# A change to a kernel

A Trainium2 kernel in raw Bass. Each change is traced through the code before it is run; then its result is given, and at the end why.

## The inputs

From the reference program:

~~~python
D_MODEL = 1024
BATCH = 1
SEQ = 256
DEPTH = 1
DEC_BATCH = 8
DEC_SEQ = 16
PAST_LEN = 256
CHUNK = 64
S5_WIDTH = 512
S5_GROUP = 16
S5_GROUPS = S5_WIDTH // S5_GROUP
S5_STATE = 64
RET_HEADS = 4
RET_DK = 128
RET_DV = 256
RET_QK = RET_HEADS * RET_DK
RET_V = RET_HEADS * RET_DV
ROPE_BASE = 10000.0
MOE_GROUPS = 4
MOE_EXPERTS = 8
MOE_TOPK = 2
MOE_FF = 256
EPS = 1e-6
IN_SPLITS = (S5_WIDTH, RET_QK, RET_QK, RET_V, RET_V, D_MODEL, D_MODEL)
IN_WIDTH = S5_WIDTH + 2 * RET_QK + 2 * RET_V + 2 * D_MODEL
kernel_name = 'hybrid_s5_retention_hmoe_stream_step'
~~~

The reference program's inputs, by name, type and shape:

~~~text
x_prompt: float32 [1, 256, 1024]
x_sample: float32 [8, 16, 1024]
state_s5_re: float32 [1, 8, 32, 64]
state_s5_im: float32 [1, 8, 32, 64]
state_ret: float32 [1, 8, 4, 128, 256]
c_prompt: float32 [1, 1024]
c_sample: float32 [8, 1024]
w_ada: float32 [1, 1024, 6144]
b_ada: float32 [1, 6144]
norm1: float32 [1, 1024]
norm2: float32 [1, 1024]
w_in: float32 [1, 1024, 5632]
s5_a_re: float32 [1, 32, 64]
s5_a_im: float32 [1, 32, 64]
s5_log_dt: float32 [1, 32]
s5_b_re: float32 [1, 32, 64, 16]
s5_b_im: float32 [1, 32, 64, 16]
s5_c_re: float32 [1, 32, 16, 64]
s5_c_im: float32 [1, 32, 16, 64]
s5_d: float32 [1, 512]
s5_w_glu: float32 [1, 512, 512]
s5_b_glu: float32 [1, 512]
w_s5_out: float32 [1, 512, 1024]
w_ret_out: float32 [1, 1024, 1024]
w_out: float32 [1, 1024, 1024]
w_rg: float32 [1, 1024, 4]
b_rg: float32 [1, 4]
w_re: float32 [1, 4, 1024, 8]
b_re: float32 [1, 4, 8]
w1: float32 [1, 4, 8, 1024, 256]
w3: float32 [1, 4, 8, 1024, 256]
w2: float32 [1, 4, 8, 256, 1024]
final_norm: float32 [1024]
~~~

## The kernel

This version passes the check below. Parts that the changes do not touch are left out, as marked.

~~~python
import numpy as np
import concourse.bass as bass
from concourse import mybir
from contextlib import ExitStack
D = 1024
SEQ = 256
STREAMS = 8
FRAMES = 16
T = 3
NTOK = T * 128
KD = D // 128
S5W = 512
NST = 16
# ... lines 14 to 21 left out
NCOND = 1 + STREAMS
# ... lines 23 to 29 left out
LC = 4
NCH = NTOK // LC
NPC = SEQ // LC
V_DT, V_ARE, V_AIM, V_N1, V_N2, V_D, V_BG, V_BR = 0, 16, 32, 48, 56, 64, 68, 72
V_N = 73
C_ID, C_UP, C_ONE, C_IOTA, C_PAR, C_PAIR, C_REV, C_PT, C_HALF, C_NEG = 0, 128, 256, 384, 512, 544, 576, 608, 613, 616
# ... lines 36 to 38 left out
def shape_constants():
# ... lines 40 to 76 left out
    starts[:, NPC::FRAMES // LC] = 0.0
    rec = np.zeros((128, 2, T, META), f)
    for k in range(2):
        rec[:, k, :, 0] = p[:, None] + 128 * np.arange(T) - NO_ROW
        rec[:, k, :, 1] = rec[:, k, :, 0] + NTOK * k
    return {"c_keep": c, "c_spread": spread.reshape(128, -1), "c_ret": r, "c_mask": mask, "c_starts": starts,
            "c_rec": rec.reshape(128, -1)}
def build(nc, A):
    f32, i32, f32r = mybir.dt.float32, mybir.dt.int32, mybir.dt.float32r
    ALU, ACT, AX = mybir.AluOpType, mybir.ActivationFunctionType, mybir.AxisListType
    MUL, ADD, SUB = ALU.mult, ALU.add, ALU.subtract
    ctx = ExitStack()
    with ctx:
# ... lines 90 to 95 left out
               ctx.enter_context(nc.sbuf_tensor("working", [128, WORDS - WEIGHTS], f32))]
# ... lines 97 to 101 left out
        def at(off, *shape, dt=None):
            n = int(np.prod(shape))
            assert off + n <= WEIGHTS or WEIGHTS <= off and off + n <= WORDS, (off, shape)
            v = mem[0][:, off:off + n] if off < WEIGHTS else mem[1][:, off - WEIGHTS:off - WEIGHTS + n]
            if dt is not None:
                v = v.bitcast(dt)
            return shaped(v, *shape)
        def part_at(off, *shape):
            n = int(np.prod(shape))
            if (off, n) not in part_tensors:
                part_tensors[off, n] = nc.alloc_sbuf_tensor_at(f"parts{off}", [128, n], f32r, offset=base + 4 * off)
            return shaped(part_tensors[off, n][:, :], *shape)
        part_tensors = {}
        class Region:
            def __init__(self, start, end):
                self.next, self.end = start, end
            def __call__(self, *shape, dt=None):
                o = self.next
                self.next += int(np.prod(shape))
                assert self.next <= self.end, (self.next, self.end)
                return at(o, *shape, dt=dt)
        PANEL, RING = 4096, 5
        UP, DOWN = KD * 2 * FF, 2 * D
        assert WEIGHTS == 4 * (UP + DOWN)
# ... lines 126 to 134 stand in the diff
        stat = keep(64)
        rec = keep(2, T, META)
        wr = keep(KD, 36)
        B0 = (keep.next + 7) // 8 * 8
        W0 = B0 + 12288
        nT = at(B0, KD, NTOK)
# ... lines 141 to 148 left out
        rot = at(B0 + 9216, 2, NST, NCH)
        early = Region(RING * PANEL, WEIGHTS)
        zT = early(4, NTOK)
        bd = at(RING * PANEL, 2, NST, 32)
        ctraw = at(W0 + 4096, 2, NST, 16)
        hfin = early(2, NST, NCOND)
        h0 = early(2, NST, STREAMS)
        h0s = early(2, NST, STREAMS)
# ... lines 157 to 159 left out
        disc = modrow[:, 1, 0:14 * NST].rearrange("p (n s) -> p n s", n=14)
        al = modrow[:, 1, 224:384].rearrange("p (r s l) -> p r s l", r=2, s=NST)
        fm = modrow[:, 1, 384:512].rearrange("p (r s m) -> p r s m", r=2, s=NST)
        rc = at(WORDS - R_N, R_N)
        work = Region(W0, WORDS - R_N)
        U = work(NST, NCH)
        uT = at(W0, 4, NTOK)
        m4 = work(4, 4 * NCH)
        hb = work(2, 2, 4, NCH + 1)
        bst = at(4 * PANEL, 2, NST, LC, 32)
        bbpad = at(W0 + 1536, 2, NST, 32)
        bbraw = at(W0 + 2560, 2, NST, 16)
        ctmp = at(W0 + 1536, 2, NST, 5, 16)
        pq = work(2, NST, 5, 32)
        toep = work(NST, 128)
        rtmp = at(work.next - NST * 128, 2, NST, 32)
# ... lines 176 to 181 stand in the diff
        oT = uT
        W1 = W0 + 1536
        ret = Region(W1, WORDS - R_N)
        qT = ret(HEADS, NTOK)
        kT = ret(HEADS, NTOK)
        rtm = at(B0 + 9216, 4, T, HEADS, 64)
# ... lines 188 to 190 left out
        s0 = [s0a[:, 0], s0a[:, 1], at(2 * PANEL + 3072, 4, DV)]
        ada1_at = [ret.next, RING * PANEL + 2048]
        sT = ret(2, 512)
        kz = ret(2, 128)
        kd = ret(2, 128)
        kvo = ret(DV)
# ... lines 197 to 202 stand in the diff
        ogT = out(KD, NTOK)
        oThigh = part_at(out.next, 4, NTOK)
        n2r = at(B0 + 6144, T, D)
        sq2 = at(B0 + 9216, 512)
        first_rows = at(B0 + 9216, T, 128)
# ... lines 208 to 220 left out
        route.next = B0 + 4096
        rows2 = at(route.next, D)
        rows2_end = route.next + D
# ... lines 224 to 244 left out
        metao = route.next
# ... lines 246 to 283 left out
        n2_d = nc.dram_tensor("n2_rows", (NTOK, D), f32).ap()
        y_d = nc.dram_tensor("expert_rows", (2 * NTOK, D), f32).ap()
        y_quarters = y_d.rearrange("r (h d) -> (r h) d", h=QUARTERS)
        full = [sem(f"bank{i}_full") for i in range(8)]
        free = [sem(f"bank{i}_free") for i in range(8)]
        act_own, dve_own, pool_own = sem("act_own"), sem("dve_own"), sem("pool_own")
        panel_in = [sem(f"panel_in{i}") for i in range(RING + 1)]
# ... lines 291 to 297 stand in the diff
                 "xgT_ready h_done silu_ready hs_ready hTp_done hT_ready y_done y_copied gate_copied idx_copied x3_ready last_up last_down y_summed y3_ssq y3_ms "
                 "y3_rstd yout_ready hf_out kv_out s0_out0 s0_out1 s0_out2 n2_out  ").split()
        S = {n: sem(n) for n in names}
        tally = {}
        class Own:
            def __init__(self, eng, own):
                self.eng, self.own = eng, own
            def __call__(self, ins, ready=None, frees=None):
                if frees is not None:
                    b, n = turns[frees]
# ... lines 308 to 329 left out
        def multiplied(eng, name):
            b, n = turns[name]
            eng.wait_ge(full[b], n)
            return ps[b]
        def copied(eng, name):
            b, n = turns[name]
            eng.wait_ge(free[b], n)
# ... lines 337 to 346 left out
        def panel(key, kt, width):
            return at(place[panel_at[key]] * PANEL, kt, width)
        def panel_high(key, kt, width):
            return part_at(high_place[key] * PANEL, kt, width)
        def panel_low(key, kt, width):
            return part_at(place[panel_at[key]] * PANEL, kt, width)
# ... lines 353 to 355 left out
        def last_users(i, words=None):
            lo, hi = words or (place[i] * PANEL, (place[i] + 1) * PANEL)
            found = {}
            for j in range(i):
                for q in [place[j]] + ([high_place[panels[j]]] if panels[j] in high_place else []):
                    if q * PANEL < hi and (q + 1) * PANEL > lo:
                        found[q] = j
            return sorted(set(found.values()))
        def released(eng, key):
            if key[0] == "ada" and key[2] < 3:
                eng.wait_ge(S["ada_read"], key[2] + 1)
# ... lines 367 to 370 left out
        def high_place_free(eng, key):
            q = high_place[key]
            for j in last_users(panel_at[key], (q * PANEL, (q + 1) * PANEL)):
# ... lines 374 to 378 left out
        ident = const[:, C_ID:C_ID + 128]
        @block.tensor
        def _(pe):
            mm = nc.tensor.matmul
# ... lines 383 to 387 left out
            def ada_part(j):
# ... lines 389 to 392 left out
                for k in (2 * j, 2 * j + 1):
                    for c in range(4):
                        ins = mm(o[32 * c:32 * c + 32, :], condT[:, k, :],
                                 panel(("ada", 0, j), 2, 2048)[:, k % 2, 512 * c:512 * c + 512], start=k == 0, stop=k == KD - 1)
                if j < 3:
                    ins.then_inc(S["ada_read"], 1)
                else:
                    filled(ins, ("ada", 0))
            def ada_half(m, k):
# ... lines 402 to 409 left out
                for c in range(4):
                    ins = mm(o[32 * c:32 * c + 32, :], condT[:, k, :], at(at_ + 512 * c, 512), start=k == 0, stop=k == KD - 1)
                if k < KD - 1:
                    ins.then_inc(S["ada_read"], 1)
                else:
                    filled(ins, ("ada", m))
            def adaT(m, bank=None):
                copied(pe, ("ada", m))
                transposes(("adaT", m), [(128 * c, 128, 128, modrow[:, m, 128 * c:128 * c + 128]) for c in range(4)], bank)
            def split_gemm(name, key, t, high, low, kt, width=512, lo=0, ready=None):
# ... lines 420 to 423 left out
                for k in range(kt):
                    if ready and k % 2 == 0:
                        pe.wait_ge(S[ready], k // 2 + 1)
                    for n, (x, w) in enumerate(((high, whi), (high, wlo), (low, whi))):
                        ins = mm(o[:, :], x[:, k, 128 * t:128 * t + 128], w[:, k, lo:lo + 512],
# ... lines 429 to 431 left out
            def chan_gemm(name, wv, c, rhs, kt):
                o = turn(name)
                for k in range(kt):
                    ins = mm(o[:, 0:NTOK], wv[:, k, 128 * c:128 * c + 128], rhs[:, k, :], start=k == 0, stop=k == kt - 1)
# ... lines 436 to 442 left out
            def modulated(name, k):
                if k % 2 == 0:
                    pe.wait_ge(S[f"prompt_{name}"], k // 2 + 1)
                else:
                    copied(pe, (name, "P", k // 2))
                if k % 4 == 0:
                    copied(pe, (name, "S", k // 4))
# ... lines 450 to 454 left out
            for g in range(2):
                prompt_transposes("xT", x_in, g, 1 + g)
            ada_part(3)
            for g in range(2):
                stream_transposes("xT", x_in, g, 4 + g)
            for g in range(2, 4):
                prompt_transposes("xT", x_in, g, (3, 7)[g - 2])
            adaT(0, 6)
            panel_arrived(pe, ("in", 0))
            def chunk_inputs(a):
                copied(pe, ("u", a))
                copied(pe, ("BT", 2 * a))
                copied(pe, ("BT", 2 * a + 1))
                for r in range(2):
                    o = turn(("bu", a, r), 5 + r)
                    for q in range(4):
                        ins = mm(o[:, NCH * q:NCH * q + NCH], bt(4 * a + q, r), U[:, 4 * a + q, :], start=True, stop=True)
                    filled(ins, ("bu", a, r))
            def within_chunks(a):
# ... lines 474 to 483 stand in the diff
                        for m in range(LC):
                            ins = mm(o[32 * m:32 * m + 32, 128 * q + 32 * m:128 * q + 128], bd[:, r, i, :],
                                     pq[:, r, i, 0:LC - m, :].rearrange("p l c -> p (l c)"), start=False,
                                     stop=q == 3 and r == 1, skip_group_check=True)
                filled(ins, ("T", a))
            def y_sum(a):
                copied(pe, ("T", a))
                pe.wait_ge(S["h_ready"], a + 1)
                o = turn(("y", a), 4)
                for m in range(LC):
                    for n in range(3):
                        for q in range(4):
                            i = 4 * a + q
                            if n == 0:
                                w, v = toep[:, i, 32 * m:32 * m + 32], U[:, i, :]
                            else:
                                w, v = pq[:, n - 1, i, 1 + m, :], hb[:, a % 2, n - 1, q, 0:NCH]
                            ins = mm(o[32 * q:32 * q + 32, m:NTOK:LC], w, v, start=m == 0 and n == 0,
                                     stop=m == LC - 1 and n == 2, skip_group_check=True)
                filled(ins, ("y", a))
            def u_chunks(c, banks):
                wv = panel(("in", 0), KD, 512)
                o = [turn(("u", c + n), bank) for n, bank in enumerate(banks)]
                for k in range(KD):
                    if c == 0:
                        modulated("xT", k)
                    for n in range(2):
                        ins = mm(o[n][:, 0:NTOK], wv[:, k, 128 * (c + n):128 * (c + n) + 128], nT[:, k, :],
# ... lines 512 to 515 left out
            def b_transposes(first, last):
                pe.wait_ge(S["bst_ready"], 4)
# ... lines 518 to 531 left out
            def scores(h):
                copied(pe, ("qT", h))
                copied(pe, ("kT", h))
                o = turn(("s", h))
                mm(o[:, 0:256], kT[:, h, 0:128], qT[:, h, 0:256], start=True, stop=True)
                mm(o[:, 256:384], kT[:, h, 128:256], qT[:, h, 128:256], start=True, stop=True)
                filled(mm(o[:, 384:512], kT[:, h, 256:384], qT[:, h, 256:384], start=True, stop=True), ("s", h))
            for j in range(18):
                key = ("in", 1 + j // 3)
                split_gemm((*key, j % 3), key, j % 3, high1, nTlow, KD, ready="n1_split")
# ... lines 542 to 549 left out
                if j == 14:
                    pe.wait_ge(S["rope_done"], 2)
                    by_head(0, "qT")
                if j == 15:
                    pe.wait_ge(S["rope_done"], 4)
                    by_head(1, "kT")
            scores(0)
            pe.wait_ge(S["z_ready"], 4)
            pe.wait_ge(S["glu_in"], 16)
            for c in range(4):
                chan_gemm(("glu", c), at(ada1_at[1], 4, 512), c, zT, 4)
            def head(h):
# ... lines 562 to 583 left out
                for half in range(2):
                    n = 2 * h + half
                    pe.wait_ge(S[f"s0_in{n % 3}"], 16 * (n // 3 + 1))
                    for b in range(4):
                        b8 = 4 * half + b
                        j = 32 * (b8 // 2)
                        ins = mm(o[j:j + 32, 0:DV], qx[:, h, b8, :], s0[n % 3][:, b, :], start=False, stop=b8 == 7,
                                 skip_group_check=True)
# ... lines 592 to 800 left out
            for n, bank in enumerate(SUMS):
# ... lines 802 to 807 left out
                mm(ps[bank][:, :], lastoh[t], rows2[:, half], start=False, stop=True).then_inc(S["y_summed"], 1)
        @block.sync
        def _(sp):
# ... lines 811 to 815 left out
            def ada1_load(k):
                if k < 2:
                    multiplied(sp, ("y", 3))
                else:
                    sp.wait_ge(S["ada_read"], 3 + k - 1)
                n = ada1_place(k)
                sp.dma_start(at(ada1_at[n], 2048), half_panel(1, k)).then_inc(S[f"ada_in{n}"], 16)
            def glu_load():
                sp.wait_ge(S["ada_read"], 3 + KD - 1)
                sp.dma_start(at(ada1_at[1], 2048), A["p_glu"][0, :, :]).then_inc(S["glu_in"], 16)
            def ada2_load(k):
# ... lines 827 to 831 left out
                else:
                    sp.wait_ge(S["ada_read"], 3 + KD - 1 + k - 1)
                sp.dma_start(at(ada2_at[k % 2], 2048), half_panel(2, k)).then_inc(S[f"ada_in{k % 2}"], 16)
            for i, key in enumerate(panels):
                for j in last_users(i):
                    released(sp, panels[j])
                if key == ("in", 9):
                    sp.wait_ge(S["oT_ready"], 4)
                    sp.wait_ge(S["hf_out"], 16)
                if key == ("in", 2):
                    multiplied(sp, ("BT", 7))
                    sp.wait_ge(S["bd_ready"], 1)
# ... lines 844 to 846 left out
                sp.dma_start(at(place[i] * PANEL, PANEL), d).then_inc(panel_in[place[i]], 16)
                if key == ("in", 1):
                    sp.wait_ge(S["bst_ready"], 4)
# ... lines 850 to 901 left out
            for t in range(T):
                for g in range(2):
                    copied(sp, ("x2T", t, g))
# ... lines 905 to 918 left out
            for hf in range(2):
                to = wdown[:, 0].rearrange("p e (k h d) -> p (e k) h d", k=2, h=2)[:, :, hf, :]
                of = A["p_down"][PAIRS - 1, :, :, :].rearrange("p e (k h d) -> p (e k) h d", k=2, h=2)[:, :, hf, :]
                sp.dma_start(to, of).then_inc(S["last_down" if hf else "down_in0"], 16)
# ... lines 923 to 940 left out
        def _(act):
            run = Own(act, act_own)
            A_ = nc.scalar.activation
            cp = nc.scalar.copy
            act.dma_start(vecs[:, 0:V_N], A["vecs"]).then_inc(S["vecs_in"], 16)
# ... lines 946 to 949 left out
            run(A_(disc[:, 0, :], vecs[:, V_DT:V_DT + NST], ACT.Exp), "disc_exp")
            act.wait_ge(S["expin_ready"], 1)
            run(A_(disc[:, 2, :], disc[:, 1, :], ACT.Exp), "disc_exp")
            run(A_(disc[:, 1, :], disc[:, 1, :], ACT.Exp, scale=float(LC)), "disc_exp")
            act.wait_ge(S["ang_ready"], 1)
            run(A_(disc[:, 5, :], disc[:, 4, :], ACT.Sin), "disc_sin")
            run(A_(disc[:, 6, :], disc[:, 4, :], ACT.Sin, scale=0.5), "disc_sin")
            act.wait_ge(S["cond_in"], 16)
            run(A_(condT, condraw, ACT.Silu), "silu_c")
            def compact(dst, src, ready):
                for par in range(2):
                    half = slice(64 * par, 64 * par + 64)
                    run(cp(dst[half], src[half, :, :, 16 * par:16 * par + 16]), ready)
            act.wait_ge(S["bb_in"], 16)
            compact(bbraw, bbpad, "bb_ready")
# ... lines 965 to 979 stand in the diff
                    run(cp(scsh[:, vec, 4 * j:4 * j + 4, :], o[:, :, 2 * half + j, 0:NCOND]),
                        frees=("adaT", m) if n == len(pieces) - 1 else None)
            def modulate(name, sc, sh):
                act.wait_ge(S[f"scales{sc}"], 1)
                for k in range(KD):
                    o = multiplied(act, (name, "P", k // 2))
                    ins = A_(nT[:, k, 0:SEQ], o[:, 256 * (k % 2):256 * (k % 2) + 256], ACT.Identity,
                             scale=scsh[:, sc, k, 0:1], bias=scsh[:, sh, k, 0:1])
                    if k % 2 == 0:
                        run(ins, f"prompt_{name}")
                    else:
                        run(ins, frees=(name, "P", k // 2))
            mod_columns(0)
            modulate("xT", 1, 0)
            def leading_parts(key):
                panel_arrived(act, key)
                high_place_free(act, key)
                run(cp(panel_high(key, PANEL, 1), panel(key, PANEL, 1)), "w_high")
            for g in range(2):
                copied(act, ("xT", "S", g))
            def u_out(c):
                o = multiplied(act, ("u", c))
# ... lines 1002 to 1008 stand in the diff
                else:
                    act.wait_ge(S["scanned"], 2 * a)
                for q in range(4):
                    run(A_(decay[:, q, :], starts, ACT.Copy, scale=disc[:, 1, 4 * a + q:4 * a + q + 1]), "decay_ready")
            def toep_out(a):
# ... lines 1014 to 1022 stand in the diff
                    run(cp(bt_most[:, g] if g < 6 else bt_last[:, g - 6], o[:, :]), frees=("BT", g))
            run(cp(high1, nT), "n1_high")
            leading_parts(("in", 1))
            b_out(0, 3)
            u_out(0)
            u_out(1)
# ... lines 1029 to 1038 stand in the diff
                if p <= 2:
                    run(cp(qk[:, p - 1, t, :], o[:, :]), frees=("in", p, t))
                elif p <= 4:
                    run(cp(vv[:, t, 512 * (p - 3):512 * (p - 3) + 512], o[:, :]), frees=("in", p, t))
                else:
                    if j == 12:
                        act.wait_ge(S["rope_done"], 4)
                    run(A_(gg[:, t, 512 * (p - 5):512 * (p - 5) + 512], o[:, :], ACT.Silu), frees=("in", p, t))
# ... lines 1047 to 1052 left out
                if j in (14, 15):
                    n, dst = {14: ("qT", qT), 15: ("kT", kT)}[j]
                    for h in range(HEADS):
                        o = multiplied(act, (n, h))
                        run(cp(dst[:, h, :], o[:, 0:NTOK]), frees=(n, h))
            leading_parts(("in", 7))
            act.wait_ge(S["h_ready"], 4)
            act.dma_start(A["o_s5"], hfin).then_inc(S["hf_out"], 16)
            for c in range(4):
                o = multiplied(act, ("glu", c))
                run(A_(uT[:, c, :], o[:, 0:NTOK], ACT.Sigmoid, bias=vecs[:, V_BG + c:V_BG + c + 1]), frees=("glu", c))
            def gate_out(p, t):
                o = multiplied(act, ("in", p, t))
                run(A_(gates[:, p - 7, t, :], o[:, :], ACT.Sigmoid), frees=("in", p, t))
            def o_squares(h):
                for t in range(T):
                    o = multiplied(act, ("oA", h) if t < 2 else ("oB", h))
                    run(A_(oj, o[:, DV * (t % 2):DV * (t % 2) + DV], ACT.Square,
                           accum_out=stat[:, 8 + T * h + t:9 + T * h + t]), "o_ssq")
# ... lines 1072 to 1082 left out
            for k in range(KD):
                o = multiplied(act, ("ogT", k))
                run(cp(ogT[:, k, :], o[:, 0:NTOK]), frees=("ogT", k))
            run(A_(bdiag, ident[:, 0:36], ACT.Copy, scale=vecs[:, V_BR:V_BR + 1]), "bias_ready")
# ... lines 1087 to 1090 left out
            for v in range(2):
                for hf in range(2):
                    o = multiplied(act, ("g1", v, hf))
                    run(cp(gte[:, v, 512 * hf:512 * hf + 512], o[:, :]), frees=("g1", v, hf))
            for k in range(KD):
                o = multiplied(act, ("mT", k))
                run(cp(nT[:, k, :], o[:, 0:NTOK]), frees=("mT", k))
            def gate2_out(v, hf):
                o = multiplied(act, ("g2", v, hf))
                act.wait_ge(S["x2_ready"], T * (hf + 1))
                run(cp(gte[:, v, 512 * hf:512 * hf + 512], o[:, :]), frees=("g2", v, hf))
            def squares(hf, t):
                act.wait_ge(S["x2_ready"], 1 + (t if hf == 0 else T + TILES.index(t)))
                col = (24, 36)[hf] + t
                run(A_(sq2, x2[:, t, 512 * hf:512 * hf + 512], ACT.Square, scale=1.0 / 32.0, accum_out=stat[:, col:col + 1]), "n2_ssq")
            def late_norm(t):
                act.wait_ge(S["n2_rstd"], TILES.index(t) + 1)
                run(A_(n2r[:, t, 512:D], x2[:, t, 512:D], ACT.Copy, scale=stat[:, 54 + t:55 + t]), "xn2_late")
            def modulate2(t):
                act.wait_ge(S["scales3"], 1)
                o = multiplied(act, ("x2T", t, 0))
                for k in range(4):
                    ins = A_(nT[:, k, 128 * t:128 * t + 128], o[:, 128 * k:128 * k + 128], ACT.Identity,
                             scale=scsh[:, 3, k, 0:1], bias=scsh[:, 2, k, 0:1])
# ... lines 1115 to 1144 left out
            def rows_copy(t, u, first=False):
# ... lines 1146 to 1148 left out
                for c in range(2):
# ... lines 1150 to 1153 left out
                    cp(at(B0 + u * 1024 + 512 * c, 512), ps[c][:, :]).then_inc(S["xgT_ready"], 1)
            def silu(t, u, first=False):
# ... lines 1156 to 1159 left out
                A_(hs[:, u, :], ps[2 + u][:, 0:FF], ACT.Silu).then_inc(S["silu_ready"], 1)
                if not first:
                    act.wait_ge(S["y_copied"], 2 * i - 2)
                cp(gatecol[:, u, :], metaf[:, bass.ds(i, 1), 2]).then_inc(S["gate_copied"], 1)
            def rows_out(t, u, first=False, last=False):
# ... lines 1165 to 1172 left out
                for hf in range(2):
                    if last and hf:
                        act.wait_ge(S["y_done"], i + 1)
                    to = rows2 if last else yb[:, u, :]
# ... lines 1177 to 1217 left out
        def _(dve):
# ... lines 1219 to 1221 left out
            def bc(v, axis, n):
                v = v.unsqueeze(axis)
                shape = list(v.shape)
                shape[axis] = n
                return v.broadcast_to(shape)
# ... lines 1227 to 1263 left out
            def product(out, a, b, re=True):
# ... lines 1265 to 1269 left out
                run(tt(out, t1[:, :, 0:n], t2[:, :, 0:n], SUB if re else ADD))
# ... lines 1271 to 1275 left out
            for n in (1, 2):
                lo, hi = (1, 2) if n == 1 else (1, 3)
                by = [al[:, r, :, n:n + 1].broadcast_to([128, NST, n]) for r in range(2)]
# ... lines 1279 to 1285 left out
            for r in range(2):
                product(fm[:, r, :, 0:2], [fm[:, r2, :, 2:4] for r2 in range(2)],
                        [al[:, r2, :, 2:3].broadcast_to([128, NST, 2]) for r2 in range(2)], r == 0)
            by_lag = lambda v, n: bc(v, 2, n)
            by_chan = lambda v: bc(v, 3, 16)
            dve.wait_ge(S["bb_ready"], 2)
            for n, (x, y) in enumerate(((0, 0), (1, 1), (0, 1), (1, 0))):
                run(tt(bprod[:, n], by_chan(fm[:, x]), by_lag(bbraw[:, y], LC), MUL))
            def mod_rows(m):
# ... lines 1295 to 1299 left out
                run(tt(modrow[:, m, :], o[:, :], adab, ADD), frees=("ada", m))
            def scales(vec, norm, m):
                copied(dve, ("adaT", m))
                run(stt(scsh[:, vec], scsh[:, vec], 1.0, bc(vecs[:, norm:norm + KD], 2, NCOND), ADD, MUL), f"scales{vec}")
            def modulate(name, sc, sh):
                for g in range(2):
                    ks = slice(4 * g, 4 * g + 4)
                    o = multiplied(dve, (name, "S", g)).rearrange("p (k b f) -> p k b f", k=4, f=FRAMES)
                    smp = nT[:, ks, SEQ:NTOK].rearrange("p k (b f) -> p k b f", f=FRAMES)
                    run(tt(smp, o, bc(scsh[:, sc, ks, 1:NCOND], 3, FRAMES), MUL))
                    run(tt(smp, smp, bc(scsh[:, sh, ks, 1:NCOND], 3, FRAMES), ADD), frees=(name, "S", g))
            def b_by_lag(r, op):
                for par in range(2):
                    half = slice(64 * par, 64 * par + 64)
                    run(tt(bst[half, r, :, :, 16 * par:16 * par + 16], bprod[half, 2 * r], bprod[half, 2 * r + 1], op), "bst_ready")
            dve.wait_ge(S["zeroed"], 1)
            b_by_lag(0, SUB)
            mod_rows(0)
            scales(1, V_N1, 0)
            modulate("xT", 1, 0)
            b_by_lag(1, ADD)
            run(nc.vector.tensor_copy(bd, bst[:, :, :, LC - 1, :]), "bd_ready")
            dve.wait_ge(S["ct_ready"], 2)
            dve.wait_ge(S["zeroed"], 2)
            for r in range(2):
                run(tt(ctmp[:, 0], by_lag(ctraw[:, 0], 5), by_chan(al[:, r]), MUL))
                run(tt(ctmp[:, 1], by_lag(ctraw[:, 1], 5), by_chan(al[:, 1 - r]), MUL))
                for par in range(2):
                    half = slice(64 * par, 64 * par + 64)
                    dst = pq[half, r, :, :, 16 * par:16 * par + 16]
                    if r == 0:
                        run(tt(dst, ctmp[half, 0], ctmp[half, 1], SUB), "pq_ready")
                    else:
                        run(stt(dst, ctmp[half, 0], -1.0, ctmp[half, 1], MUL, SUB), "pq_ready")
            dve.wait_ge(S["scan_in"], 32)
            for r in range(2):
                run(tt(h0s[:, r], h0[:, r], bc(d_(1), 2, STREAMS), MUL))
            def split(v, high, low, ready):
                run(nc.vector.tensor_copy(high, v))
                run(tt(low, v, high, SUB), ready)
            def split_panel(n):
                key = split_keys[6 + n]
                panel_arrived(dve, key)
                high_place_free(dve, key)
                split(panel(key, PANEL, 1), panel_high(key, PANEL, 1), panel_low(key, PANEL, 1), "w_split")
            def lesser_parts(n, lo=0, hi=PANEL):
                key = split_keys[n]
                dve.wait_ge(S["w_high"], n + 1)
# ... lines 1348 to 1355 stand in the diff
            def states(a):
                turns_ = rot[:, :, 4 * a:4 * a + 4, :].rearrange("p r q c -> p r (q c)")
                m = [m4[:, n, :] for n in range(4)]
                twice = lambda v: bc(v, 1, 2)
                by_pair = lambda v: v.rearrange("p r (q c) -> p r q c", q=4)
                if a == 0:
                    dve.wait_ge(S["rot_ready"], 1)
                for r in range(2):
                    o = multiplied(dve, ("bu", a, r))[:, 0:4 * NCH]
                    run(tt(m4[:, r::2, :], turns_, twice(o), MUL), frees=("bu", a, r))
                run(tt(m[0], m[0], m[3], ADD))
                run(tt(m[1], m[1], m[2], SUB))
                first = by_pair(m4[:, 0:2, :])[:, :, :, NPC::FRAMES // LC]
                run(tt(first, first, h0s[:, :, 4 * a:4 * a + 4, :], ADD))
                dve.wait_ge(S["decay_ready"], 4 * (a + 1))
                for r in range(2):
                    run(nc.vector.tensor_tensor_scan(m[2 + r], decay.rearrange("p q c -> p (q c)"), m[r], 0.0, MUL, ADD), "scanned")
# ... lines 1373 to 1376 left out
                run(tt(m4[:, 0:2, :], rot[:, :, 4 * a:4 * a + 4, :].rearrange("p r q c -> p r (q c)"), twice(m[2]), MUL))
                for r in range(2):
                    run(tt(h[:, r], turns_[:, 1 - r], m[3].rearrange("p (q c) -> p q c", q=4), MUL))
                run(tt(h[:, 0], tmp[:, 0], h[:, 0], SUB))
                run(tt(h[:, 1], tmp[:, 1], h[:, 1], ADD))
                if a < 2:
# ... lines 1383 to 1396 stand in the diff
            for r in range(2):
                for t in range(T):
                    copied(dve, ("in", 1 + r, t))
                x1, x2_ = (qk[:, r].rearrange("p t (h s d) -> p t h s d", h=HEADS, s=2)[:, :, :, s, :] for s in range(2))
                cos, sin = (bc(rope[:, :, 2 * r + s, :], 2, HEADS) for s in range(2))
                run(tt(tmp[0], x1, cos, MUL))
# ... lines 1403 to 1405 left out
                run(tt(x1, tmp[0], tmp[1], SUB), "rope_done")
                run(tt(x2_, tmp[2], tmp[3], ADD), "rope_done")
            lesser_parts(5)
            def keys_and_scores(h):
# ... lines 1410 to 1415 left out
                run(tt(kz, bc(qk[:, 1, 2, ks], 1, 2), bc(rc[:, R_ZM + 2 * h:R_ZM + 2 * h + 2], 2, 128), MUL), "kz_ready")
# ... lines 1417 to 1420 left out
                run(tt(sT[:, h % 2, :], o[:, :], msk[:, h % 2, :], MUL), frees=("s", h))
            def retention(h):
# ... lines 1423 to 1426 left out
                run(nc.vector.tensor_copy(kvo, o[:, 0:DV]), frees=("kvp", h))
# ... lines 1428 to 1430 left out
                for b2 in range(4):
                    o = multiplied(dve, ("kvs", h, b2))
                    st = s0[(2 * h + b2 // 2) % 3][:, 2 * (b2 % 2):2 * (b2 % 2) + 2, :]
                    run(stt(st, st, float(np.exp(lg_ * FRAMES)), o.rearrange("p (b d) -> p b d", b=2), MUL, ADD),
                        frees=("kvs", h, b2))
                dve.wait_ge(S["o_ssq"], T * (h + 1))
                run(ts(stat[:, 28:31], stat[:, 8 + T * h:11 + T * h], 1.0 / DV, EPS, MUL, ADD), "o_ms")
                dve.wait_ge(S["o_rstd"], h + 1)
                for t in range(T):
# ... lines 1440 to 1442 left out
                    run(stt(g, o[:, DV * (t % 2):DV * (t % 2) + DV], stat[:, 51 + t:52 + t], g, MUL, MUL), "og_ready")
                    if t:
                        run(ts(stat[:, 61:62], o[:, 0:1], 0.0, None, MUL), frees=name)
            dve.wait_ge(S["zeroed"], 3)
            for h in range(HEADS):
                copied(dve, ("qT", h))
                qs = qT[:, h, SEQ:NTOK].rearrange("p (j r f) -> p j r f", r=2, f=FRAMES)
                xi = bc(rc[:, R_XI + FRAMES * h:R_XI + FRAMES * h + FRAMES], 1, 4)
# ... lines 1451 to 1455 left out
            for c in range(4):
                copied(dve, ("glu", c))
                run(tt(oT[:, c, :], uT[:, c, :], zT[:, c, :], MUL), "oT_ready")
            for h in range(HEADS):
                retention(h)
                if h == 1:
                    lesser_parts(7, 0, PANEL // 2)
                if h == 2:
                    lesser_parts(7, PANEL // 2)
# ... lines 1465 to 1472 left out
            for k in range(0, KD, 2):
                copied(dve, ("ogT", k))
# ... lines 1475 to 1576 left out
            run(tt(tg.rearrange("p k t e -> p k (t e)"), foh.rearrange("p k t e -> p k (t e)"), bc(o[:, 0:T * NEXP], 1, 2), MUL),
                frees="rank")
# ... lines 1579 to 1625 left out
            with dve.If(passes > 1):
# ... lines 1627 to 1629 left out
                run(tt(soh2, bc(kt6(slot), 2, 128), bc(iota, 1, 2 * T), ALU.is_equal), "later_work")
                run(tt(coh2, bc(kt6(column), 2, LATER), bc(iota[:, PAIRS:PAIRS + LATER], 1, 2 * T), ALU.is_equal), "later_work")
                run(tt(cval2, bc(coh2, 3, META), bc(rec6, 2, LATER), MUL), "cval2_ready")
# ... lines 1633 to 1638 left out
            for v in range(2):
                for hf in range(2):
                    copied(dve, ("g2", v, hf))
            dve.wait_ge(S["tables_in"], 64)
            def mean_square(t):
                dve.wait_ge(S["y3_ssq"], t + 1)
                run(ts(stat[:, 44 + t:45 + t], stat[:, 40 + t:41 + t], 1.0 / D, EPS, MUL, ADD), "y3_ms")
# ... lines 1646 to 1654 left out
            def normed(t):
                dve.wait_ge(S["y3_rstd"], t + 1)
                run(stt(yout[:, t, :], x2[:, t, :], stat[:, 57 + t:58 + t], fnorm, MUL, MUL), "yout_ready")
# ... lines 1658 to 1662 left out
        def _(pool):
            run = Own(pool, pool_own)
            tt = nc.gpsimd.tensor_tensor
            def bc(v, axis, n):
                v = v.unsqueeze(axis)
                shape = list(v.shape)
                shape[axis] = n
                return v.broadcast_to(shape)
# ... lines 1671 to 1679 left out
            for n in range(2):
# ... lines 1681 to 1684 left out
                run(tt(x, rtmp[:, 0, :, 0], rtmp[:, 1, :, 0], SUB))
                run(tt(y, rtmp[:, 1, :, 1], rtmp[:, 1, :, 1], ADD))
            def doubled(n):
                cr, ci = re[:, :, n - 1:n].broadcast_to([128, NST, n]), im[:, :, n - 1:n].broadcast_to([128, NST, n])
# ... lines 1689 to 1692 left out
                run(tt(re[:, :, n:2 * n], ta, tb, SUB))
# ... lines 1694 to 1696 left out
            for n in (1, 2):
                doubled(n)
            pool.wait_ge(S["x_ms"], 1)
            run(tt(stat[:, 48:51], stat[:, 4:7], half, ALU.pow), "x_rstd")
            for n in (4, 8, 16, 32):
                doubled(n)
# ... lines 1703 to 1714 stand in the diff
            pool.wait_ge(S["h_ready"], 4)
            for h in range(2):
                pool.dma_start(msk[:, h, :], A["c_mask"][h, :, :]).then_inc(S[f"mask_in{h}"], 16)
            def states_in(n):
                pool.dma_start(s0[n % 3], A["s0"][n // 2, :, 4 * (n % 2):4 * (n % 2) + 4, :]).then_inc(S[f"s0_in{n % 3}"], 16)
# ... lines 1720 to 1724 left out
            copied(pool, ("ada", 1))
            pool.dma_start(adab, A["b_ada"][2, :, :]).then_inc(S["adab_later_in"], 16)
            for h in range(HEADS):
                copied(pool, ("kvp", h))
                if h + 2 < HEADS:
                    copied(pool, ("s", h))
                    pool.dma_start(msk[:, h % 2, :], A["c_mask"][h + 2, :, :]).then_inc(S[f"mask_in{h % 2}"], 16)
                pool.dma_start(A["o_retp"][h, :, :], kvo).then_inc(S["kv_out"], 16)
                for n in (2 * h, 2 * h + 1):
                    copied(pool, ("kvs", h, 2 * (n % 2) + 1))
# ... lines 1735 to 1738 left out
                run(tt(stat[:, 51:54], stat[:, 28:31], half, ALU.pow), "o_rstd")
# ... lines 1740 to 1752 left out
            for n, t in enumerate(TILES):
                pool.wait_ge(S["n2_ms"], n + 1)
                run(tt(stat[:, 54 + t:55 + t], stat[:, 32 + t:33 + t], half[:, 0:1], ALU.pow), "n2_rstd")
# ... lines 1756 to 1769 left out
            def gather_rows(to, index, ready):
                pool.nop(nofuse=True)
                nc.gpsimd.indirect_dma_start(out=to, out_offset=None, in_=n2_d, in_offset=ind(ap=index, axis=0),
                                             bounds_check=NTOK - 1, oob_is_err=False).then_inc(S[ready], 16)
            def scatter_rows(of, index, ready):
                pool.nop(nofuse=True)
                nc.gpsimd.indirect_dma_start(out=y_d, out_offset=ind(ap=index, axis=0), in_=of, in_offset=None,
                                             bounds_check=2 * NTOK - 1, oob_is_err=False).then_inc(S[ready], 16)
# ... lines 1778 to 1905 left out
~~~

## The check

Each version is built for the chip and then run in the instruction-level simulator with its race detector on. The run must end, and the outputs must be finite and agree with the reference within bounds. A version can fail by a data race, a semaphore race, a deadlock, NaN or inf, wrong values, a read of memory that it has not written, or a refusal by the build. The simulator fills memory that was never written with NaN and refuses most reads of bytes that still belong to an earlier tile.

## Change 1, to the kernel above

~~~diff
--- before.py
+++ after.py
@@ -126,9 +126,10 @@
         keep = Region(WEIGHTS, WORDS)
         const = keep(C_N)
         vecs = keep(76)
-        skips = keep(NST)
+        keep.next += 11
         DEAD = keep.next
         condT = keep(KD, 32)
+        Z0 = keep.next + 2 * 512 + NTOK
         modrow = keep(3, 512)
         scsh = keep(4, KD, NCOND)
         adab = keep(512)
@@ -176,6 +177,8 @@
         ctpad = at(work.next - NST * 64, 2, NST, 32)
         bprod = at(RING * PANEL, 4, NST, LC, 16)
         factor_tmp = at(W0 + 3072, 2, NST, 2)
+        zero = part_at(Z0, 128)
+        du = [at(2 * PANEL + 3072, NTOK), at(2 * PANEL + 3072 + NTOK, NTOK), modrow[:, 0, 0:NTOK], modrow[:, 2, 0:NTOK]]
         def bt(i, r):
             v = bt_most[:, i // 2] if i < 12 else bt_last[:, i // 2 - 6]
             return v[:, 128 * (2 * (i % 2) + r):128 * (2 * (i % 2) + r) + 128]
@@ -197,6 +200,7 @@
         oj = ret(DV)
         ada2_at = [WORDS - 5 * D, WORDS - 2 * D]
         high1 = part_at(2 * PANEL, KD, NTOK)
+        high1_words = high1.rearrange("p k n -> p (k n)")
         highT = high1
         nTlow, oTlow, ogTlow = part_at(B0, KD, NTOK), part_at(W0, 4, NTOK), part_at(W1, KD, NTOK)
         out = Region(W1, WORDS)
@@ -291,7 +295,7 @@
         names = ("const_in cond_in vecs_in x_in scan_in bb_in ct_in adab_in adab_later_in tables_in mask_in0 mask_in1 "
                  "s0_in0 s0_in1 s0_in2 x2_in ys_in0 ys_in1 ys_in2 y_half cleared "
                  "silu_c x_ssq x_ms x_rstd xn_ready scales1 scales3 prompt_xT modulated_act modulated_dve first_ready disc_exp expin_ready ang_ready disc_sin rotation_ready zeroed "
-                 "skips_ready bb_ready ct_ready bst_ready bd_ready pq_ready diag_ready u_copied ada_read decay_ready rot_ready scanned h_ready z_ready oT_ready rope_done "
+                 "zero_ready bb_ready ct_ready bst_ready bd_ready pq_ready u_copied ada_read decay_ready rot_ready scanned h_ready z_ready oT_ready rope_done "
                  "qx_ready kd_ready kz_ready o_ssq o_ms o_rstd og_ready merged x2_ready "
                  "np_found xn2_late bias_ready weights_ready later_work n2_ssq n2_ms n2_rstd xn2_ready e_in_ready e_out_ready sel_ready records_ready later_records cval_ready cval2_ready "
                  "np_ready w_split w_high n1_high n1_split ada_in0 ada_in1 glu_in oT_split ogT_split mT_split up_in0 up_in1 up_in2 up_late0 up_late1 up_late2 h_half down_in0 down_in1 down_in2 gathered0 gathered1 gathered2 scattered0 scattered1 rows_out tr_done "
@@ -474,10 +478,9 @@
                 if a == 0:
                     pe.wait_ge(S["pq_ready"], 4)
                     pe.wait_ge(S["bd_ready"], 1)
-                    pe.wait_ge(S["diag_ready"], 4)
+                    pe.wait_ge(S["zero_ready"], 1)
                 o = turn(("T", a), a)
-                mm(o[:, :], ident, toep[:, 4 * a:4 * a + 4, :].rearrange("p q c -> p (q c)"), start=True, stop=False,
-                   skip_group_check=True)
+                mm(o[:, :], zero, high1_words[:, 0:512], start=True, stop=False, skip_group_check=True)
                 for q in range(4):
                     i = 4 * a + q
                     for r in range(2):
@@ -965,15 +968,18 @@
             act.wait_ge(S["x_in"], 16 * T)
             for t in range(T):
                 run(A_(sqj, x_in[:, t, :], ACT.Square, accum_out=stat[:, t:t + 1]), "x_ssq")
-            for q in range(4):
-                for m in range(LC):
-                    run(cp(skips[32 * m:32 * m + 32, 4 * q:4 * q + 4], vecs[32 * q:32 * q + 32, V_D:V_D + 4]), "skips_ready")
             act.wait_ge(S["x_rstd"], 1)
             for t in range(T):
                 run(A_(x_in[:, t, :], x_in[:, t, :], ACT.Copy, scale=stat[:, 48 + t:49 + t]), "xn_ready")
             act.wait_ge(S["ct_in"], 16)
             compact(ctraw, ctpad, "ct_ready")
             def mod_columns(m):
+                if m == 0:
+                    o = multiplied(act, ("adaT", 0)).rearrange("p (c v j s) -> p v j c s", c=4, v=2, j=2)
+                    to = scsh[:, 0:2].rearrange("p v (j c) s -> p v j c s", j=2)
+                    for v in range(2):
+                        run(cp(to[:, v], o[:, v, :, :, 0:NCOND]), frees=("adaT", 0) if v else None)
+                    return
                 o = multiplied(act, ("adaT", m)).rearrange("p (c j s) -> p c j s", c=4, j=4)
                 pieces = [(h, v, j) for h, v in {0: [(0, 0), (1, 1)], 1: [(1, 2)], 2: [(0, 3)]}[m] for j in range(2)]
                 for n, (half, vec, j) in enumerate(pieces):
@@ -1002,7 +1008,7 @@
                 for q in range(4):
                     for m in range(LC):
                         run(cp(U[32 * m:32 * m + 32, 4 * c + q, :], o[32 * q:32 * q + 32, m:NTOK:LC]), "u_copied")
-                run(cp(stat[:, 60:61], o[:, 0:1]), frees=("u", c))
+                run(A_(du[c], o[:, 0:NTOK], ACT.Copy, scale=vecs[:, V_D + c:V_D + c + 1]), frees=("u", c))
             def decays(a):
                 if a == 0:
                     act.wait_ge(S["scan_in"], 32)
@@ -1014,9 +1020,8 @@
                 o = multiplied(act, ("T", a))
                 run(cp(toep[:, 4 * a:4 * a + 4, :].rearrange("p q c -> p (q c)"), o[:, :]), frees=("T", a))
             def z_out(a):
-                o = multiplied(act, ("y", a))
-                run(A_(zT[:, a, :], o[:, 0:NTOK], ACT.Gelu_apprx_tanh), "z_ready")
-                run(cp(stat[:, 60:61], o[:, 0:1]), frees=("y", a))
+                copied(act, ("y", a))
+                run(A_(zT[:, a, :], zT[:, a, :], ACT.Gelu_apprx_tanh), "z_ready")
             def b_out(first, last):
                 for g in range(first, last):
                     o = multiplied(act, ("BT", g))
@@ -1029,10 +1034,10 @@
             decays(0)
             b_out(3, 8)
             u_out(2)
-            u_out(3)
             for a in range(4):
                 toep_out(a)
             leading_parts(("in", 2))
+            u_out(3)
             for j in range(18):
                 p, t = 1 + j // 3, j % 3
                 o = multiplied(act, ("in", p, t))
@@ -1348,8 +1353,9 @@
                 part = slice(lo, hi)
                 run(tt(panel_low(key, PANEL, 1)[:, part], panel(key, PANEL, 1)[:, part], panel_high(key, PANEL, 1)[:, part], SUB),
                     "w_split" if hi == PANEL else None)
+            dve.wait_ge(S["n1_high"], 1)
+            run(tt(zero, high1[:, 0, 0:128], high1[:, 0, 0:128], SUB), "zero_ready")
             lesser_parts(0)
-            dve.wait_ge(S["n1_high"], 1)
             multiplied(dve, ("u", 3))
             for k in range(0, KD, 2):
                 run(tt(nTlow[:, k:k + 2, :], nT[:, k:k + 2, :], high1[:, k:k + 2, :], SUB), "n1_split")
@@ -1383,14 +1389,21 @@
                     run(nc.vector.memset(hb[:, a % 2, :, :, 0], 0.0))
                 run(nc.vector.tensor_copy(hfin[:, :, 4 * a:4 * a + 4, :], hb[:, a % 2, :, :, NPC::FRAMES // LC]))
                 run(nc.vector.tensor_copy(hb[:, a % 2, :, :, NPC:NCH:FRAMES // LC], h0[:, :, 4 * a:4 * a + 4, :]), "h_ready")
+            def skip_added(a):
+                o = multiplied(dve, ("y", a))
+                run(tt(zT[:, a, :], du[a], o[:, 0:NTOK], ADD), frees=("y", a))
             states(0)
             lesser_parts(1)
             states(1)
+            skip_added(0)
             states(2)
             lesser_parts(2)
+            skip_added(1)
             states(3)
             lesser_parts(3)
+            skip_added(2)
             lesser_parts(4)
+            skip_added(3)
             dve.wait_ge(S["tables_in"], 48)
             rope = rc[:, R_ROPE:R_ROPE + 768].rearrange("p (t s d) -> p t s d", t=T, s=4)
             tmp = [rtm[:, n] for n in range(4)]
@@ -1703,12 +1716,6 @@
             for r in range(2):
                 run(cpy(rot[:, r, :, NPC:NCH].rearrange("p s (b k) -> p s b k", k=FRAMES // LC),
                         bc(rot[:, r, :, 0:FRAMES // LC], 2, STREAMS)), "rot_ready" if r else None)
-            pool.wait_ge(S["ct_ready"], 2)
-            pool.wait_ge(S["skips_ready"], 16)
-            for g in range(2):
-                copied(pool, ("xT", "S", g))
-            for q in range(4):
-                run(tt(toep[:, q::4, :], bc(ident, 1, 4), bc(skips[:, 4 * q:4 * q + 4], 2, 128), MUL), "diag_ready")
             copied(pool, ("ada", 0))
             pool.dma_start(adab, A["b_ada"][1, :, :]).then_inc(S["adab_later_in"], 16)
             copied(pool, ("y", 3))
~~~

### Trace

1. Hunks in order.
- `skips` becomes `keep.next += 11`. `Z0` is `modrow` start + 1024 + 384, which is `modrow[:, 2, 384:512]`.
- `zero` is an f32r view of those 128 words. `du[0..1]` lie at 11264..12032, and `du[2..3]` in rows 0 and 2 of `modrow`.
- `high1_words` is a flat view of `high1`. In the names, `zero_ready` replaces `skips_ready` and `diag_ready`.
- PE: T(a) starts from `zero` x `high1_words`, not from `ident` x `toep`.
- ACT: the skips copies go, `mod_columns(0)` has two wider copies, `u_out` writes `du`, `z_out` works in place on `zT`, and `u_out(3)` moves behind the `toep_out` loop.
- DVE: writes `zero`, and `skip_added(a)` adds `du[a]` to y(a) and frees y.
- Pool: the waits on `ct_ready`, `skips_ready` and xT S, and the four writes of `toep` with `diag_ready`, are removed.

2. Do the skip values match? Before, `toep[:, q::4]` had D[32q+c, a] on its diagonal at partition 32m+c. U holds u channel 32q+c there, and y lands in `o[32 * q:32 * q + 32, m:NTOK:LC]`. Now `du[c]` scales partition p of u(c) by `vecs[:, V_D + c]`, and `zT[:, a, :]` has the same partition order. For a=0, q=1, c=3 both give D[35, 0]. The term is equal.

3. T(a) start: `mm(o[:, :], zero, high1_words[:, 0:512], start=True ...)` is K=128, M=128, N=512, one bank. It sets the written bits over the bank, so the `start=False` matmuls with `bd` and `pq` add onto 0. The upper blocks stay 0. The writer of `zero` is DVE's `high1 - high1`, after `n1_high`; PE waits `zero_ready` >= 1. That chain also orders `high1` before PE, and finite data gives exact zeros.

4. Where do the new bytes live? `high1` fills 8192..11264 and `du[0]`, `du[1]` 11264..12032, inside place 2. `s0[2]` covers 11264..12288, but the printed pool order has `copied(pool, ("y", 3))` and `h_ready` >= 4 before `states_in` is defined, and y3 is now freed by the last reader, `skip_added(3)`. Row 1 of `modrow` (`disc`, `al`, `fm`) is untouched. Row 0 was read by `adaT(0)`, which ACT awaited in `mod_columns(0)` before `du[2]`. The keep region shrinks by 5 words, so growth is no question.

5. `mod_columns(0)`: old source column is 128c + 32(2*half+j) + s; new is 128c + 64v + 32j + s. Destination is 4j + c in both. v=1 is the last read and frees the bank. Values match, with three free dims.

6. Does DVE see `du[a]` complete? ACT's `du` write frees ("u", a); PE `chunk_inputs(a)` has `copied(pe, ("u", a))`; y_sum(a) follows through `h_ready`, and DVE waits `multiplied(dve, ("y", a))`. Ordered. y(1) needs bank 4 freed by `skip_added(0)`, which comes before `states(2)`; y(2) needs `skip_added(1)`, before `states(3)`; y(3) needs `skip_added(2)`. No cycle shows inside DVE.

7. `z_out` now depends on DVE, and `skip_added(3)` follows `lesser_parts(4)`, which waits `w_high` >= 5 from ACT's `leading_parts`. The places of `z_out` and `leading_parts` in ACT's j loop are left out, so a cycle there cannot be shown or excluded. Likewise `u_out(3)` after `toep_out(3)` would hang only if T(3) needed u(3)'s bank; the banks are left out.

8. `zT` at 20480 overlays `bd` (20480..21504). DVE now writes `zT[:, 0]` after y(0). T(a) for all a reads `bd`. `y_sum` comes after the T groups if the left-out calls follow the bank plan (T in 0..3, y in 4). Nothing printed contradicts that.

9. The removed pool block carried an order as well as data. Which bytes does `toep` share? `rtmp = at(work.next - NST * 128, 2, NST, 32)` is the first 1024 words of `toep`, hence i = 0..7, written by `toep_out(0)` and `toep_out(1)`. `ctpad` is the second half; its reader is ACT's own `compact`, and ACT waits for those copies on `ct_ready`.

10. Who uses `rtmp`? Pool: `run(tt(x, rtmp[:, 0, :, 0], rtmp[:, 1, :, 0], SUB))`, and the doubling steps with `ta`, `tb`, whose defining lines are left out; `rtmp`'s width of 32 is what `doubled(32)` needs. These run for n = 4, 8, 16, 32 after pool's `x_rstd` increment.

11. What orders them before ACT's copy into `toep`? Before: pool `toep` writes, `diag_ready` 4, PE T(0), ACT. Now T(0) waits `pq_ready`, `bd_ready`, `zero_ready`. `zero_ready` comes from DVE before `states(0)`, and DVE meets `rot_ready` only inside `states(0)`. ACT's `x_rstd` wait covers pool work up to `doubled(2)` only; `scan_in`, `ct_in` and the panels are DMAs of SP, and none of SP's printed waits before them is behind pool's last doublings. `toep_out` itself has only `multiplied(act, ("T", a))`.

12. Could another path close it? `chunk_inputs(1)` needs banks 5 and 6 freed by `states(0)`, which is behind `rot_ready`. If PE issued it before `within_chunks(0)`, T(0) would be ordered after the doubling. The call order is left out. However, `chunk_inputs(0)` alone needs nothing from `states(0)`, and T(0) is independent of bu(1), so the printed waits give no such edge. The Trainium skill's overview page says the engines run independently and synchronize only through semaphores, so pool finishing early in time is no order.

13. Weighing: values, zero operand, `du` storage and y's bank hand-over hold. The exposed place is `rtmp` under `toep`: pool's last doublings against ACT's `toep_out(0)`, which lost `diag_ready` and gained no wait on `rot_ready`. A race detector should report it on any schedule unless an unseen PE order covers it. A hang through the left-out ACT order ranks second. The forecast is a data race.

Verdict before the run: it fails with a data race (chance of passing: 38 in 100).

### Result

The version failed with a data race.

~~~text
RaceCondition: Single-core race (core 0)
WRITE(working) without proper synchronization with prior op READ(working) which is Pool instruction #38, but this WRITE is only synchronized with Pool instructions through #32.
Prior Instruction I-5724 :  PL TensorTensor wait:S[pool_own]>=29 out=[dt.float32@working_set+14428:[[28624, 128], [96, 16], [1, 4]]] in=[dt.float32@working_set+25704:[[28624, 128], [32, 16], [1, 4]], dt.float32@working_set+26216:[[28624, 128], [32, 16], [1, 4]]] op=AluOpType.add  update:S[pool_own]++1
Current Instruction I-3857 : ACT TensorCopy wait:S[bank0_full]>=3 out=[dt.float32@working_set+25704:[[28624, 128], [1, 512]]] in=[dt.float32@bank0_set:[[512, 128], [1, 512]]]  update:S[bank0_free]++1
~~~

## Trying a fix

Step 11 found this: ACT's bank0 copy into `toep` (`working_set+25704`) knows Pool only through #32, while Pool's #38 still reads `rtmp` at 25704 and 26216. The repair must order `toep_out(0)` after the last doubling; `rot_ready` marks that, waited where the bytes are written.

~~~diff
--- before.py
+++ after.py
@@ -1018,4 +1018,6 @@
                     run(A_(decay[:, q, :], starts, ACT.Copy, scale=disc[:, 1, 4 * a + q:4 * a + q + 1]), "decay_ready")
             def toep_out(a):
+                if a == 0:
+                    act.wait_ge(S["rot_ready"], 1)
                 o = multiplied(act, ("T", a))
                 run(cp(toep[:, 4 * a:4 * a + 4, :].rearrange("p q c -> p (q c)"), o[:, :]), frees=("T", a))
~~~

`rot_ready` is raised by Pool's copy that follows `doubled(32)`, so it covers every `rtmp` read, and later `toep_out` calls follow in ACT order. On the printed lines Pool needs only `x_ms` beforehand, so the wait should close no cycle. The remaining risk is a second fault behind the first: the left-out places of `z_out` against `lesser_parts(4)`, or the new tenants of `modrow`. A pass is the likelier outcome. Chance of passing: 74 in 100.

The patched version passed the check.

The run confirms that ordering `toep_out(0)` behind `rot_ready` removes the race and closes no cycle; the patched version was not run on a chip. The patch cures the fault and keeps the whole change. The overlap that it forbids, of ACT's first `toep` copy with Pool's doublings, was the race itself; beyond that, the copy now also waits for Pool's two `rot` copies after `doubled(32)`. PE's `if a == 0` block, where `diag_ready` was awaited, would serve as well, but would hold T(0) back too.

## Why change 1 failed

A WRITE over another engine's scratch must be ordered after that engine's last use of those bytes, by a wait of its own or through a chain of other engines. Before the change, Pool wrote `toep` itself after the doublings, and PE's `pe.wait_ge(S["diag_ready"], 4)` before T(0) carried that order to ACT.

A chip would be exposed too: the Trainium skill's architecture overview calls unsynced access to the same memory a real hazard. A copy that landed between Pool's write and read of `rtmp` would spoil `rot`, and a later doubling's write of `rtmp` would spoil `toep`; whether timing would reach either was not run.

The trace in hindsight. The forecast was right, by the real cause. Steps 9 to 11 decided it. The message bears out the limit that step 11 set on ACT's `x_rstd` wait: the read it names covers 4 columns for each of 16 states, which is a step of `doubled(4)`.

Step 3 is false in "The upper blocks stay 0": partition block m is accumulated in columns 32m to 127 of each 128, so the blocks below the diagonal, columns 0 to 32m-1, stay 0.

Step 7 is too narrow in "would hang only if T(3) needed u(3)'s bank": a `chunk_inputs(3)` ahead of T(3) on PE, with its `copied(pe, ("u", a))`, would hang as well.

Steps 7, 8 and 12 rested on left-out call orders. The first result settles step 12: no unseen PE order covered the pair. The hang feared in step 7 stands in the same lines of the patched version, which ran to the end; step 8's `zT` over `bd` passed there as well.

To carry over. When a change deletes an engine's writes to a buffer together with their semaphore, list what else that engine kept in the same words. Then check that the next writer is still ordered, directly or through other engines, after that engine's last use of the scratch.
